# A change to a kernel

A Trainium2 kernel in Tile. Each change is traced through the code before it is run; then its result is given, and at the end why.

## The inputs

From the reference program:

~~~python
D_MODEL = 2048
BATCH = 1
SEQ = 256
DEPTH = 1
N_MEM = 256
D_MIX = D_MODEL
GROUP_W = D_MIX // 4
GLA_HEADS = 4
GLA_DV = GROUP_W // GLA_HEADS
GLA_DK = GLA_DV // 2
GLA_QK = GLA_HEADS * GLA_DK
GLA_V = GLA_HEADS * GLA_DV
GLA_RANK = 16
GLA_GATE_NORM = 16.0
GLA_CHUNK = 64
FNET_GROUPS = 4
FNET_CH = GROUP_W // FNET_GROUPS
HY_W = GROUP_W
HY_ORDER = 2
HY_BANDS = 16
HY_EMB = 2 * HY_BANDS + 1
HY_FFN = 64
HY_DECAY_SLOW = -math.log(1e-2) / 1.5
HY_DECAY_FAST = -math.log(1e-2) / 0.3
SC_W = GROUP_W
SHORT_W = 3
IN_SPLITS = (GLA_QK, GLA_QK, GLA_V, GLA_V, 2 * GLA_RANK, GROUP_W, 3 * HY_W, 3 * SC_W)
D_IN = 2 * GLA_QK + 2 * GLA_V + 2 * GLA_RANK + GROUP_W + 3 * HY_W + 3 * SC_W
XA_HEADS = 4
XA_HD = D_MODEL // XA_HEADS
D_FF = ((8 * D_MODEL // 3 + 255) // 256) * 256
EPS = 1e-6
DEPTH_2 = 2
CHUNK = 64
Q_BLOCK = 128
N_A = DEPTH_2 // 2
N_B = DEPTH_2 - N_A
CONV_E = D_MODEL
CONV_WIDTH = 31
DIFF_HEADS = 8
DIFF_HEAD_DIM = 128
DIFF_V = DIFF_HEADS * 2 * DIFF_HEAD_DIM
def setup_inputs(seed=0):
    out = dict(first_inputs(seed))
    for name, value in second_inputs(seed + 1).items():
        if name != "x":
            out[name + "_2"] = value
    return out
def setup_inputs(seed=0):
    import zlib
    import numpy as np
    out = dict(_drawn_inputs(seed))
    spreads = {}
    factors = {'gla_gk_b': 4.565,
     'gla_norm_g': 8.0,
     'hy_ffn_b1': 8.0,
     'hy_ffn_b2': 7.66,
     'hy_sin_freq': 8.0,
     'grp_norm_g': 3.203,
     'mem_norm_g': 8.0,
     'a_norm_g_2': 4.831,
     'a_dw_b_2': 2.892,
     'a_ln_g_2': 6.014,
     'a_ln_b_2': 6.394,
     'kv_norm_g_2': 5.857,
     'k_norm_g_2': 8.0,
     'b_norm_g_2': 6.071,
     'b_q_norm_g_2': 8.0,
     'b_subln_g_2': 8.0}
    for name, (base, spread) in spreads.items():
        noise = np.random.default_rng([zlib.crc32(name.encode()), seed]).standard_normal(out[name].shape)
        drawn = base * np.exp(spread * noise) if base else spread * noise
        out[name] = __import__('jax').numpy.asarray(drawn.astype(out[name].dtype))
    for name, factor in factors.items():
        out[name] = (out[name] * factor).astype(out[name].dtype)
    return out
~~~

## The kernel

This version passes the check below. Parts that the changes do not touch are left out, as marked.

~~~python
import math
from contextlib import ExitStack
import numpy as np
import concourse.bass as bass
import concourse.tile as tile
from concourse import mybir
from concourse._compat import with_exitstack
F32 = mybir.dt.float32
R32 = mybir.dt.float32r
I32 = mybir.dt.int32
AF = mybir.ActivationFunctionType
ALU = mybir.AluOpType
AX = mybir.AxisListType
P = 128
D = 2048
S = 256
DFF = 5632
EPS = 1e-6
TAPS = 31
NARROW = 2
LAM_INIT = 0.8 - 0.6 * math.exp(-0.3 * (2 - 1))
NEG = -3.0e38
IN_CHUNKS = (("hv", 2080), ("hx1", 2592), ("hx2", 3104), ("qk", 0), ("v", 512), ("g", 1024),
             ("f", 1568), ("sc", 4128), ("sh", 4640), ("sb", 3616))
LR0 = 1536
VEC = (("n0", 16), ("n1", 16), ("n2", 16), ("mem", 16), ("fin", 16), ("an", 16), ("kvn", 16), ("bn", 16),
       ("dwb", 16), ("lng", 16), ("lnb", 16), ("glag", 1), ("grp", 12), ("hyw", 36), ("scw", 12),
       ("kng", 1), ("qng", 1), ("subg", 2), ("hb1", 1), ("hb2", 1), ("hfr", 1), ("dww", TAPS * 16))
VOFF = {}
_o = 0
for _n, _c in VEC:
    VOFF[_n] = _o
    _o += _c
NVEC = _o
@with_exitstack
def two_block_kernel(ctx: ExitStack, tc: tile.TileContext, io: dict, dbg=None, stop=None):
    nc = tc.nc
    PS = bass.MemoryType.PSUM
    cpool = ctx.enter_context(tc.tile_pool(name="cpool", bufs=1))
    gpool = ctx.enter_context(tc.tile_pool(name="gpool", bufs=30))
    wpool = ctx.enter_context(tc.tile_pool(name="wpool", bufs=6))
    spool = ctx.enter_context(tc.tile_pool(name="spool", bufs=2))
    accp = ctx.enter_context(tc.tile_pool(name="accp", bufs=4, space=PS))
    auxp = ctx.enter_context(tc.tile_pool(name="auxp", bufs=4, space=PS))
    count = [0]
    def g(shape, dt=F32, name="g"):
        count[0] += 1
        return gpool.tile([P] + shape, dt, tag="g", name=f"{name}_{count[0]}")
    def small(shape, name, bufs=6):
        count[0] += 1
        return spool.tile([P] + shape, F32, tag=name, name=f"{name}_{count[0]}", bufs=bufs)
    def const(shape, name, dt=F32):
        return cpool.tile(shape, dt, tag=name, name=name)
    def act(out, in_, func=AF.Copy, **kw):
        nc.scalar.activation(out=out, in_=in_, func=func, **kw)
    def tt(out, a, b, op, eng=None):
        (eng or nc.vector).tensor_tensor(out=out, in0=a, in1=b, op=op)
    def stt(out, a, s, b, op0, op1):
        nc.vector.scalar_tensor_tensor(out=out, in0=a, scalar=s, in1=b, op0=op0, op1=op1)
    def ts(out, a, s1, op0, s2=None, op1=None):
        if op1 is None:
            nc.vector.tensor_scalar(out=out, in0=a, scalar1=s1, scalar2=None, op0=op0)
        else:
            nc.vector.tensor_scalar(out=out, in0=a, scalar1=s1, scalar2=s2, op0=op0, op1=op1)
    def mm(out, lhsT, rhs, start=True, stop=True):
        nc.tensor.matmul(out, lhsT=lhsT, rhs=rhs, start=start, stop=stop)
    def mm3(out, a, b, start=True, stop=True):
        mm(out, a[0], b[0], start, False)
        mm(out, a[0], b[1], False, False)
        mm(out, a[1], b[0], False, stop)
    def at_(pair, *idx):
        return tuple(x[idx] for x in pair)
    def tr(out, in_, n=P):
        nc.tensor.transpose(out, in_, ident[:n, :n])
    def rsqrt(out, t, name, pause=1):
        u = small(list(t.shape[1:]), "ru" + name)
        if pause:
            yield pause
        act(u, t, AF.Sqrt)
        if pause:
            yield pause
        nc.vector.reciprocal(out=out, in_=u)
        stt(u, out, -0.5, out, ALU.mult, ALU.mult)
        tt(u, u, t, ALU.mult)
        stt(out, u, 1.5, out, ALU.add, ALU.mult)
    def rstd(out, ss, n, name, pause=1):
        t = small(list(ss.shape[1:]), "rt" + name)
        ts(t, ss, 1.0 / n, ALU.mult, EPS, ALU.add)
        yield from rsqrt(out, t, name, pause)
    def sumsq(out, x):
        j = small([512], "junk", 1)
        act(j[:, : x.shape[-1]], x, AF.Square, accum_out=out)
    ident = const([P, P], "ident")
    vec = const([P, NVEC], "vec")
    negt = const([P, 2], "negt")
    ind = const([P, 2], "ind")
    hyw1 = const([33, 64], "hyw1")
    hyw2 = const([64, 64], "hyw2")
    ones = const([P, 1], "ones")
    neglam = const([P, 1], "neglam")
    ga = const([P, 16], "ga")
    r = {k: const([P, 2], "r_" + k) for k in ("x", "mem", "q", "qk", "f", "b")}
    r34 = const([P, 2, 2], "r_34")
    r["h3"], r["h34"] = r34[:, 0, :], r34[:, 1, :]
    def V(name, i=0, n=P):
        o = VOFF[name] + i
        return vec[:n, o : o + 1]
    tasks = []
    banks = [4]
    done = set()
    def spawn(gen, beside=False):
        tasks.append([gen, 0, beside])
    def take(n):
        while banks[0] < n:
            yield
        banks[0] -= n
        count[0] += 1
        return [auxp.tile([P, 512], F32, tag="aux", name=f"aux{count[0]}_{i}") for i in range(n)]
    def give(n):
        banks[0] += n
    def until(*names):
        while not all(n in done for n in names):
            yield
    def step():
        turns = 2 if "mixers" not in done else 3
        for t in list(tasks):
            if t[1] > 0:
                t[1] -= 1
                continue
            if t[2] and not turns:
                continue
            try:
                w = next(t[0])
                t[1] = (w or 1) - 1
                if w and t[2]:
                    turns -= 1
            except StopIteration:
                tasks.remove(t)
    LH = {}
    def transpose_chunk(ps, x):
        for b in range(2):
            pv = ps[b].rearrange("p (q t) -> p q t", q=2)
            for q in range(2):
                for t in range(2):
                    tr(pv[:, q, t * P : (t + 1) * P], x[:, t, (2 * b + q) * P : (2 * b + q + 1) * P])
    def split_from(name, j, srcs, gains=None):
        hi = g([4, S], R32, "hi")
        lo = g([4, S], R32, "lo")
        if gains is None:
            for b in range(2):
                h = hi[:, 2 * b : 2 * b + 2, :]
                act(h, srcs[b])
                tt(lo[:, 2 * b : 2 * b + 2, :], srcs[b], h.bitcast(F32), ALU.subtract)
        else:
            for k in range(4):
                src = srcs[k // 2][:, k % 2, :]
                act(hi[:, k, :], src, scale=gains[k])
                stt(lo[:, k, :], src, gains[k], hi[:, k, :].bitcast(F32), ALU.mult, ALU.subtract)
        LH[name, j] = (hi, lo)
    def parts_of(src, shape, name, gain=None, n=P):
        pair = g(shape, R32, name + "h"), g(shape, R32, name + "l")
        put_parts(pair, src, gain, n)
        return pair
    def put_parts(pair, src, gain=None, n=P):
        hi, lo = pair[0][:n], pair[1][:n]
        if gain is None:
            act(hi, src)
            tt(lo, src, hi.bitcast(F32), ALU.subtract)
        else:
            act(hi, src, scale=gain)
            stt(lo, src, gain, hi.bitcast(F32), ALU.mult, ALU.subtract)
    def halves(ps):
        return [p.rearrange("p (q t) -> p q t", q=2) for p in ps]
    def to_lhs(x, *targets):
        ps = yield from take(2)
        transpose_chunk(ps, x)
        for name, j, gains in targets:
            split_from(name, j, halves(ps), gains)
        give(2)
    units = []
    def chunk(lhs, w, kunits, done_cb, n=512):
        box = {}
        res = []
        for i, (j, u) in enumerate(kunits):
            res.append(dict(lhs=(lhs, j), w=w, u=u, box=box, first=i == 0, last=i == len(kunits) - 1,
                            cb=done_cb, n=n))
        return res
    def narrow(lhs, w, us, done_cb):
        box = {}
        return [dict(lhs=(lhs, 2 * i), w=w, u=u, box=box, first=i == 0, last=i == 1, cb=done_cb, n=256)
                for i, u in enumerate(us)]
    def pair_order(a, b):
        return a[:-1] + b[:-1] + a[-1:] + b[-1:]
    RAW, AHEAD = 3, 2
    WARM, ROWS0 = 14, 2
    CONV_STEP, LAG1, LAG2 = 13, 2, 2
    split_at = [0]
    dma_at = [0]
    raws = {}
    parts = {}
    def emit_dma(i):
        u = units[i]
        if i == 0:
            t = wpool.tile([P, 4, 512], F32, tag="raw", name="raw0", bufs=RAW)
            for h in range(2):
                nc.sync.dma_start(out=t[:, 2 * h : 2 * h + 2, :], in_=io[u["w"]][u["u"]][:, 2 * h : 2 * h + 2, :])
            raws[i] = t
            return
        if u["w"] == "lr":
            return
        t = wpool.tile([P, 4, 512], F32, tag="raw", name=f"raw{i}", bufs=RAW)
        nc.sync.dma_start(out=t, in_=io[u["w"]][u["u"]])
        raws[i] = t
    def emit_split(h):
        i, hf = divmod(h, 2)
        u = units[i]
        if dma_at[0] <= i:
            emit_dma(i)
            dma_at[0] = i + 1
        if u["w"] == "lr":
            if hf == 0:
                lrw = g([16, 32], name="lrw")
                nc.gpsimd.dma_start(out=lrw, in_=io["lrw"])
                ab = g([16, 2, 32], R32, name="lrs")
                act(ab[:, :, 0, :], lrw)
                tt(ab[:, :, 1, :], lrw, ab[:, :, 0, :].bitcast(F32), ALU.subtract)
                parts[i, 0] = ab
            return
        src = raws[i][:, 2 * hf : 2 * hf + 2, :]
        a = wpool.tile([P, 2, 512], R32, tag="wh", name=f"wh{h}")
        b = wpool.tile([P, 2, 512], R32, tag="wl", name=f"wl{h}")
        act(a, src)
        tt(b, src, a.bitcast(F32), ALU.subtract, u.get("eng"))
        parts[i, hf] = (a, b)
        if hf == 1:
            del raws[i]
    def ahead(h):
        h = min(h, 2 * len(units))
        while split_at[0] < h:
            emit_split(split_at[0])
            split_at[0] += 1
            i = split_at[0] // 2
            while dma_at[0] < min(i + RAW, len(units)):
                emit_dma(dma_at[0])
                dma_at[0] += 1
    def emit_mm(i, hf):
        u = units[i]
        box = u["box"]
        if u["first"] and hf == 0:
            box["ps"] = [accp.tile([P, 512], F32, tag="acc", name=f"acc{i}_{t}") for t in range(2)]
        ps = box["ps"]
        if u["w"] == "lr":
            if hf:
                return
            w = parts.pop((i, 0)).rearrange("p k a n -> p k (a n)")
            for k in range(16):
                for e, x in enumerate(LH["x", k // 4]):
                    mm(ps[0][:64, :S], w[:, k, :], x[:, k % 4, :], k + e == 0, k + e == 16)
            return
        wh, wl = parts.pop((i, hf))
        if u["n"] == 256:
            wh, wl = (w.rearrange("p k (a n) -> p (k a) n", a=2) for w in (wh, wl))
            ks = [(u["lhs"][1] + hf, q, q) for q in range(4)]
        else:
            ks = [(u["lhs"][1], 2 * hf + q, q) for q in range(2)]
        n = u["n"]
        for e, (j, k, q) in enumerate(ks):
            hi, lo = LH[u["lhs"][0], j]
            f = u["first"] and hf == 0 and e == 0
            l = u["last"] and hf == 1 and e == len(ks) - 1
            for t in range(2):
                o = ps[t][:, :n]
                a, b = hi[:, k, t * P : (t + 1) * P], lo[:, k, t * P : (t + 1) * P]
                mm(o, a, wh[:, q, :], f, False)
                mm(o, a, wl[:, q, :], False, False)
                mm(o, b, wh[:, q, :], False, l)
    def late(u):
        yield from until("r x")
        u["cb"](u["box"]["ps"])
    def run():
        for i, u in enumerate(units):
            l, j = u["lhs"]
            keys = [(l, j)] if u["n"] == 512 else [(l, j), (l, j + 1)] if u["n"] == 256 else [(l, k) for k in range(4)]
            n = 0
            while not all(k in LH for k in keys):
                step()
                n += 1
                assert n < 200, (keys, u["w"], i, [t[0].__name__ for t in tasks])
            for hf in range(2):
                emit_mm(i, hf)
                ahead(int(2 * i + hf + 1 + 2 * AHEAD))
            if u["last"]:
                if "r x" in done:
                    u["cb"](u["box"]["ps"])
                else:
                    spawn(late(u))
            step()
        n = 0
        while tasks:
            step()
            n += 1
            if stop is not None and n > 60:
                break
            assert n < 500, [t[0].__name__ for t in tasks]
    def scaled(ps, rr, func=AF.Copy, name="ev", n=512):
        o = g([2, n], name=name)
        for t in range(2):
            act(o[:, t, :], ps[t][:, :n], func, scale=rr[:, t : t + 1])
        return o
    X = {}
    MIX = {}
    def load_chunk(src, c, name):
        o = g([2, 512], name=name)
        nc.gpsimd.dma_start(out=o, in_=io[src].rearrange("(t p) d -> p t d", p=P)[:, :, c * 512 : (c + 1) * 512])
        return o
    class Rows:
        def __init__(self, key, eng):
            self.key, self.eng, self.acc = key, eng, None
        def add(self, raw):
            act(raw, raw, AF.Square)
            if self.acc is None:
                self.acc = raw
            else:
                tt(self.acc, self.acc, raw, ALU.add, self.eng)
        def finish(self):
            acc, key = self.acc, self.key
            for n in (2, 1):
                tt(acc[:, 0:n, :], acc[:, 0:n, :], acc[:, n : 2 * n, :], ALU.add, self.eng)
            yield 1
            (ps,) = yield from take(1)
            for t in range(2):
                mm(ps[:, t : t + 1], acc[:, 0, t * P : (t + 1) * P], ones)
            ss = small([2], "ss" + key, 1)
            nc.vector.tensor_copy(ss, ps[:, 0:2])
            give(1)
            yield from rstd(r[key], ss, D, key, 0 if key == "x" else 1)
            if key == "x":
                ts(r["qk"], r["x"], 0.125, ALU.mult)
                done.add("r x")
    def finish_stats(ss, out, n, key):
        s2 = small([2, 2], "s2" + key, 1)
        tt(s2, ss[:, 0:2, :], ss[:, 2:4, :], ALU.add)
        s1 = small([2], "s1" + key, 1)
        tt(s1, s2[:, 0, :], s2[:, 1, :], ALU.add)
        yield from rstd(out, s1, n, key)
    def load_rows(src, j, q=None):
        raw = g([4, S], name="raw" + src)
        (q or nc.gpsimd).dma_start(out=raw, in_=io[src][:, 4 * j : 4 * j + 4, :])
        return raw
    def operand(raw, name, gains, j):
        rv = raw.rearrange("p (a q) t -> p a q t", a=2)
        split_from(name, j, [rv[:, 0], rv[:, 1]], gains)
    def mem_operands():
        yield from until("in sc")
        rows = Rows("mem", nc.gpsimd)
        raws = [load_rows("memT", j) for j in range(2)]
        yield from until("in sh")
        for j in range(4):
            raw = raws.pop(0)
            operand(raw, "mem", [V("mem", 4 * j + k) for k in range(4)], j)
            rows.add(raw)
            if j < 2:
                raws.append(load_rows("memT", j + 2))
            yield 1
        yield from rows.finish()
    def mix_done(y, grp, gains):
        ss = small([2], "ssg%d" % grp, 1)
        for t in range(2):
            sumsq(ss[:, t : t + 1], y[:, t, :])
        yield 1
        rr = small([2], "rg%d" % grp, 1)
        yield from rstd(rr, ss, 512, "g%d" % grp)
        for t in range(2):
            act(y[:, t, :], y[:, t, :], scale=rr[:, t : t + 1])
        yield 1
        yield from to_lhs(y, ("mix", grp, gains))
    def short_conv(x, wname, wbase):
        ps = yield from take(2)
        transpose_chunk(ps, x)
        hv = halves(ps)
        y = g([4, S], name="scy")
        for k in range(4):
            w = [V(wname, (wbase + k) * 3 + j) for j in range(3)]
            src = hv[k // 2][:, k % 2, :]
            act(y[:, k, :], src, scale=w[1])
            stt(y[:, k, 1:S], src[:, 0 : S - 1], w[0], y[:, k, 1:S], ALU.mult, ALU.add)
            stt(y[:, k, 0 : S - 1], src[:, 1:S], w[2], y[:, k, 0 : S - 1], ALU.mult, ALU.add)
        give(2)
        yield 2
        ps = yield from take(2)
        for t in range(2):
            for k in range(4):
                tr(ps[t][:, k * P : (k + 1) * P], y[:, k, t * P : (t + 1) * P])
        return ps
    def hyena_short(i):
        n = ("hv", "hx1", "hx2")[i]
        yield 1
        ps = yield from short_conv(MIX.pop(n), "hyw", 4 * i)
        o = g([2, 512], name=n + "c")
        for t in range(2):
            act(o[:, t, :], ps[t])
        give(2)
        MIX[n + "c"] = o
        done.add(n + "c")
    def reduce_sin(out, x, n):
        k = g([S], name="sk")
        magic = 12582912.0
        ts(k[:n], x, 1.0 / (2 * math.pi), ALU.mult, magic, ALU.add)
        ts(k[:n], k[:n], magic, ALU.subtract)
        c1 = 6.28125
        c2 = float(np.float32(2 * math.pi - c1).view(np.uint32) & np.uint32(0xFFFFF000))
        c2 = float(np.array([int(c2)], np.uint32).view(np.float32)[0])
        c3 = 2 * math.pi - c1 - c2
        for c in (c1, c2, c3):
            stt(x, k[:n], -c, x, ALU.mult, ALU.add)
        lim = 3.1415925
        ts(x, x, lim, ALU.min, -lim, ALU.max)
        act(out, x, AF.Sin)
    def hyena_filter():
        def loaded(shape, name, src, n=P):
            raw = g(shape, name=name)
            nc.sync.dma_start(out=raw[:n], in_=src)
            yield 2
            return parts_of(raw[:n], shape, name, n=n)
        featT = g([S], name="featT")
        nc.sync.dma_start(out=featT[:33], in_=io["featT"])
        w3 = []
        for o in range(2):
            w3.append((yield from loaded([2, 512], "hyw3", io["hyw3"][:, o], 64)))
        hprev = None
        for layer in range(2):
            (ps,) = yield from take(1)
            if layer == 0:
                mm(ps[:64, :S], hyw1, featT[:33])
            else:
                mm(ps[:64, :S], hyw2, hprev[:64])
            x = g([S], name="sx")
            ts(x[:64], ps[:64, :S], V("hb1" if layer == 0 else "hb2", 0, 64), ALU.add, V("hfr", 0, 64), ALU.mult)
            give(1)
            h = g([S], name="sh")
            reduce_sin(h[:64], x[:64], 64)
            hprev = h
            yield 1
        hp = parts_of(hprev[:64], [S], "shp", n=64)
        fqs = g([2, 512], name="fq")
        fz = yield from loaded([2, 512], "fz", io["fz"])
        MIX["fz"] = fz
        for o in range(2):
            dec = g([2, 512], name="dec")
            nc.sync.dma_start(out=dec, in_=io["decay"][o : o + 1, :].partition_broadcast(P))
            sk = small([512], "skip", 1)
            nc.sync.dma_start(out=sk[0:1], in_=io["skip"][o : o + 1, :])
            yield 2
            act(dec, dec, AF.Abs)
            hh = [g([2, 512], name="hh%d" % d) for d in range(2)]
            for d in range(2):
                ps = yield from take(2)
                for t in range(2):
                    mm3(ps[t], at_(hp, slice(0, 64), slice(t * P, (t + 1) * P)), at_(w3[o], slice(0, 64), d))
                for t in range(2):
                    act(hh[d][:, t, :], dec[:, d, :], AF.Exp, scale=negt[:, t : t + 1])
                    tt(hh[d][:, t, :], ps[t], hh[d][:, t, :], ALU.mult)
                give(2)
                yield 1
            nc.vector.memset(hh[1][0:1, 0, :], 0.0)
            a = g([2, 512], name="fa")
            tt(a, hh[0], hh[1], ALU.add)
            tt(a[0:1, 0, :], a[0:1, 0, :], sk[0:1], ALU.add)
            tt(hh[1], hh[0], hh[1], ALU.subtract)
            ap = parts_of(a, [2, 512], "fa")
            yield 1
            dp = parts_of(hh[1], [2, 512], "fd")
            yield 1
            fre = g([2, 512], name="fre")
            fp = g([2, 512], name="fp")
            fq = fqs[:, o, :]
            def freq(ps, c0, x):
                for k in range(2):
                    mm3(ps, at_(fz, slice(None), k, slice(c0, c0 + P)), at_(x, slice(None), k), k == 0, k == 1)
            for b in range(2):
                ps = yield from take(2)
                freq(ps[0], b * P, ap)
                freq(ps[1], 256 + b * P, dp)
                act(fre[:, b, :], ps[0])
                act(fp[:, b, :], ps[1])
                if b == 0:
                    act(fq, ps[0])
                    nc.vector.memset(fp[0:1, 0, :], 0.0)
                give(2)
                yield 1
            (ps,) = yield from take(1)
            freq(ps, 256, ap)
            act(fq[0:1, :], ps[0:1, :])
            give(1)
            MIX["filt", o] = (fre, fp, fq)
            done.add("filt%d" % o)
            yield 1
            if o == 0:
                MIX["iz"] = yield from loaded([4, S], "iz", io["iz"])
                done.add("iz")
    def long_conv(z, o):
        fre, fp, fq = MIX.pop(("filt", o))
        fz = MIX["fz"]
        zp = parts_of(z, [2, 512], "z")
        yield from until("iz")
        iz = MIX["iz"]
        out = yield from take(2)
        yield 1
        for b in range(2):
            ps = yield from take(2)
            for q in range(2):
                for k in range(2):
                    mm3(ps[q], at_(fz, slice(None), k, slice(q * 256 + b * P, q * 256 + (b + 1) * P)),
                        at_(zp, slice(None), k), k == 0, k == 1)
            yr = g([2, 512], name="yraw")
            tmp = g([2, 512], name="ytmp")
            tt(yr[:, 0, :], ps[0], fre[:, b, :], ALU.mult)
            tt(yr[:, 1, :], ps[0], fp[:, b, :], ALU.mult)
            tt(tmp[:, 0, :], ps[1], fp[:, b, :], ALU.mult)
            tt(tmp[:, 1, :], ps[1], fq if b == 0 else fre[:, b, :], ALU.mult)
            give(2)
            tt(yr[:, 0, :], yr[:, 0, :], tmp[:, 0, :], ALU.subtract)
            tt(yr[:, 1, :], yr[:, 1, :], tmp[:, 1, :], ALU.add)
            yield 1
            yp = parts_of(yr, [2, 512], "yp")
            yield 1
            for t in range(2):
                for q in range(2):
                    mm3(out[t], at_(iz, slice(None), 2 * q + b, slice(t * P, (t + 1) * P)), at_(yp, slice(None), q),
                        b + q == 0, b + q == 2)
        return out
    def hyena():
        yield from until("hvc", "hx1c", "filt0")
        ps = yield from long_conv(MIX.pop("hvc"), 0)
        x1 = MIX.pop("hx1c")
        for t in range(2):
            tt(x1[:, t, :], ps[t], x1[:, t, :], ALU.mult)
        give(2)
        yield from until("hx2c", "filt1")
        ps = yield from long_conv(x1, 1)
        x2 = MIX.pop("hx2c")
        for t in range(2):
            tt(x2[:, t, :], ps[t], x2[:, t, :], ALU.mult)
        give(2)
        MIX.pop("fz")
        MIX.pop("iz")
        done.add("hyena")
        yield from mix_done(x2, 2, [V("grp", 4 + k) for k in range(4)])
    def gla():
        yield from until("gla in", "hyena")
        gl = g([8, P], name="gl")
        nc.sync.dma_start(out=gl, in_=io["gl"])
        gkw = g([2, 512], name="gkw")
        nc.sync.dma_start(out=gkw[:64, 0, :], in_=io["gkw"])
        nc.sync.dma_start(out=gkw[:, 1, :], in_=io["gkb"].partition_broadcast(P))
        yield 2
        glm, gmask = gl[:, 0:6], gl[:, 6:8]
        glr = g([6, P], R32, "glr")
        act(glr, glm)
        indr = small([2], "indr", 1).bitcast(R32)
        act(indr, ind)
        qk, v, sg, lr = (MIX.pop(k) for k in ("qk", "v", "g", "lr"))
        ps = yield from take(2)
        gk = g([2, 512], name="gk")
# ... lines 565 to 595 left out
        def times(kind, src, t):
            ev = e[kind][:, t, :].rearrange("p (h d k) -> p h d k", h=4, d=2)
            tt(ev, ev, src[:, t].unsqueeze(2).to_broadcast([P, 4, 2, 64]), ALU.mult)
        for t in range(2):
            gv = [x[:, t, :].rearrange("p (h d k) -> p h d k", h=4, d=2) for x in gp]
            for m in range(3):
# ... lines 602 to 611 left out
                elif m == 1:
                    act(e["eb"][:, t, :], ps, AF.Exp)
                    times("eb", q4, t)
                else:
                    act(e["el"][:, t, :], ps, AF.Exp)
                    times("el", k4, t)
# ... lines 618 to 620 left out
        def S_(n):
            return st[n // 2][:, n % 2, :]
# ... lines 623 to 723 left out
    def shortconv():
        p = MIX.pop("sp")
        yield 1
        ps = yield from short_conv(p, "scw", 0)
        y = g([2, 512], name="yd")
        for t in range(2):
            act(y[:, t, :], ps[t])
        give(2)
        yield from until("in sb")
        tt(y, y, MIX.pop("sb"), ALU.mult)
        yield 1
        yield from mix_done(y, 3, [V("grp", 8 + k) for k in range(4)])
    def in_done(name):
        def cb(ps):
            rx = r["x"]
            if name == "g":
                MIX[name] = scaled(ps, rx, AF.Silu, name)
                done.add("gla in")
            elif name == "qk":
                o = g([2, 512], name="qk")
# ... lines 744 to 751 left out
            elif name == "sh":
# ... lines 753 to 756 left out
                spawn(shortconv(), True)
            else:
                MIX[name] = scaled(ps, rx, name=name)
            if name in ("hv", "hx1", "hx2"):
                spawn(hyena_short(("hv", "hx1", "hx2").index(name)), True)
            if name == "f":
                spawn(fnet(), True)
            done.add("in " + name)
        return cb
    for c, (name, _) in enumerate(IN_CHUNKS):
        units += chunk("x", "w_in", [(j, 4 * c + j) for j in range(4)], in_done(name))
        if name == "qk":
            units += [dict(lhs=("x", 0), w="lr", u=0, box={}, first=True, last=True, cb=in_done("lr"), n=32)]
    KT, VM = {}, {}
    def key_done(h):
        def task(k):
            yield 1
            ps = yield from take(2)
            transpose_chunk(ps, k)
            o = g([4, S], name="KT")
            for b in range(2):
                act(o[:, 2 * b : 2 * b + 2, :], halves(ps)[b])
            give(2)
            KT[h] = o
        def cb(ps):
            spawn(task(scaled(ps, r["mem"], name="k")))
        return cb
    def val_done(h):
        def cb(ps):
            VM[h] = scaled(ps, r["mem"], name="VM")
        return cb
    for c in range(8):
        units += chunk("mem", "w_xkv", [(j, 4 * c + j) for j in range(4)], key_done(c) if c < 4 else val_done(c - 4))
    SSX = {}
    def residual(key, nxt, j):
        def task():
            yield 1
            for t in range(2):
                sumsq(SSX[key][:, j, t : t + 1], X[j][:, t, :])
            yield from to_lhs(X[j], *nxt(j))
            if j == 3:
                yield from finish_stats(SSX[key], r[key], D, key)
                if key == "q":
                    done.add("mixers")
                    ts(r["qk"], r["q"], 512 ** -0.5, ALU.mult)
        def cb(ps):
            if j == 0:
                SSX[key] = small([4, 2], "ss" + key, 1)
            for t in range(2):
                tt(X[j][:, t, :], X[j][:, t, :], ps[t], ALU.add)
            spawn(task())
        return cb
    def load_x():
        for c in range(4):
            X[c] = load_chunk("x", c, "X")
            yield 1
    def out_first(ps):
        pass
    MIXORD = (2, 1, 3, 0)
# ... lines 816 to 862 left out
    def q_done(h):
        def cb(ps):
            spawn(head(h, scaled(ps, r["qk"], name="q")))
        return cb
# ... lines 867 to 871 left out
    GU = {}
    def gate_done(j):
        def cb(ps):
            GU[j] = scaled(ps, r["f"], AF.Silu, "gate")
        return cb
    def up_done(j):
        def task():
            yield 1
            yield from to_lhs(GU.pop(j), ("act", j, None))
        def cb(ps):
            for t in range(2):
                stt(GU[j][:, t, :], ps[t], r["f"][:, t : t + 1], GU[j][:, t, :], ALU.mult, ALU.mult)
            spawn(task())
        return cb
    def gate_up(j):
        return (chunk("ff", "w_gate_up", [(k, 4 * j + k) for k in range(4)], gate_done(j))
                + chunk("ff", "w_gate_up", [(k, 4 * (11 + j) + k) for k in range(4)], up_done(j)))
    def add_only(c):
        def cb(ps):
            for t in range(2):
                tt(X[c][:, t, :], X[c][:, t, :], ps[t], ALU.add)
        return cb
# ... lines 894 to 919 left out
        def cb(ps):
            if c == 0:
                SSX["h3"] = small([4, 2], "ssh3", 1)
                SSX["h34"] = small([4, 2], "ssh34", 1)
            for t in range(2):
                tt(X[c][:, t, :], X[c][:, t, :], ps[t], ALU.add)
            spawn(task())
# ... lines 927 to 935 left out
    CV, ZT = {}, {}
    bst = small([2, 8, 6], "bst", 1)
    def a_done(c, n=512):
        def cb(ps):
            CV["a", c] = scaled(ps, r["h34"], name="a", n=n)
        return cb
    YQ = []
    conv_busy = [0]
    def conv_load(y, c0):
        (ps,) = yield from take(1)
        pv = ps.rearrange("p (q t) -> p q t", q=2)
        for q in range(2):
            for t in range(2):
                tr(pv[:, q, t * P : (t + 1) * P], y[:, t, c0 + q * P : c0 + (q + 1) * P])
        return pv
    def conv_feed():
        for i in range(8):
            while ("y", i) not in CV:
                yield
            if i < 2 * NARROW or i % 2 == 0:
                yield LAG1
            while len(YQ) > 1:
                yield 1
            y, c0 = CV.pop(("y", i))
            pv = yield from conv_load(y, c0)
            YQ.append((i // 2, i % 2, pv))
    def conv():
        left = CONV_STEP
        for n in range(8):
            while not YQ:
                yield 1
                left = CONV_STEP
# ... lines 968 to 973 left out
            for s in range(1, TAPS):
                for q in range(2):
                    if not left:
                        yield 1
                        left = CONV_STEP
# ... lines 979 to 985 left out
    def conv_back(c, half, acc):
        yield LAG2 if c + half < 4 else 1
        (ps,) = yield from take(1)
        if half == 0:
# ... lines 990 to 998 left out
        give(1)
        done.add("conv%d" % (2 * c + half))
    def b_done(c, n=512):
        def cb(ps):
            s = scaled(ps, r["h34"], AF.Sigmoid, "sig", n)
            a = CV.pop(("a", c))
            tt(a, a, s, ALU.mult)
            for i in range(n // 256):
                CV["y", c + i] = (a, 256 * i)
        return cb
    def z_done(c):
        def task(z):
            yield 1
            ps = yield from take(2)
            transpose_chunk(ps, z)
            o = g([4, S], name="zT")
            for b in range(2):
                act(o[:, 2 * b : 2 * b + 2, :], halves(ps)[b])
            give(2)
            ZT[c] = o
        def cb(ps):
            spawn(task(scaled(ps, r["h34"], AF.Silu, "z")))
        return cb
    def layer_norm():
        yield from until(*["conv%d" % c for c in range(8)])
        mv = small([2, 2], "mv", 1)
        for t in range(2):
# ... lines 1026 to 1033 left out
        for c in range(5):
            if c < 4:
# ... lines 1036 to 1040 left out
                give(2)
                while c not in ZT:
                    yield 1
                tt(o, o, ZT.pop(c), ALU.mult)
            if prev is not None:
                ov = prev.rearrange("p (a q) t -> p a q t", a=2)
                split_from("ao", c - 1, [ov[:, 0], ov[:, 1]])
# ... lines 1048 to 1059 left out
    def kvb(j):
        return [("kv", j, [V("kvn", 4 * j + k) for k in range(4)]), ("b", j, [V("bn", 4 * j + k) for k in range(4)])]
    for c in range(4):
        units += chunk("ao", "a_w_out", [(j, 4 * c + j) for j in range(4)], residual("b", kvb, c))
    KB, VB, QB, OB = {}, {}, {}, {}
    def lam():
        bl = g([2, 2, P], name="bl")
        nc.gpsimd.dma_start(out=bl, in_=io["lam"].partition_broadcast(P))
        yield 1
        tt(bl[:, :, 0, :], bl[:, :, 0, :], bl[:, :, 1, :], ALU.mult)
        s = small([2], "lams", 1)
        nc.vector.tensor_reduce(out=s, in_=bl[:, :, 0, :], axis=AX.X, op=ALU.add)
        act(s, s, AF.Exp)
        tt(neglam, s[:, 1:2], s[:, 0:1], ALU.subtract)
        ts(neglam, neglam, LAM_INIT, ALU.subtract)
    def qk_done(c, into, gain, scale):
        def task(x):
# ... lines 1077 to 1089 left out
            if into is QB:
                o = g([4, S], R32, "qTh"), g([4, S], R32, "qTl")
                for b in range(2):
                    put_parts(at_(o, slice(None), slice(2 * b, 2 * b + 2)), halves(ps)[b], gain)
            else:
                o = g([4, S], name="kT")
                for b in range(2):
# ... lines 1097 to 1101 left out
        def cb(ps):
            spawn(task(scaled(ps, r["b"], name="qk")), True)
        return cb
    def vb_done(c):
        def cb(ps):
            VB[c] = scaled(ps, r["b"], name="VB")
        return cb
    def diff_pair(c):
        q, k = QB.pop(c), parts_of(KB.pop(c), [4, S], "kp")
        o = g([2, 512], name="ob")
        left = [2]
        yield 1
        v = []
        spawn(diff_head(c, 0, q, k, v, o, left), True)
        yield 2
        spawn(diff_head(c, 1, q, k, v, o, left), True)
        v += parts_of(VB.pop(c), [2, 512], "vp")
    def diff_head(c, hh, q, k, v, o, left):
# ... lines 1120 to 1166 left out
        left[0] -= 1
        if not left[0]:
            OB[c] = o
    def zb_done(c):
        def task(z):
            while c not in OB:
                yield 1
            o = OB.pop(c)
            tt(o, o, z, ALU.mult)
            yield 1
            yield from to_lhs(o, ("bo", c, [V("subg", k % 2) for k in range(4)]))
        def cb(ps):
            spawn(task(scaled(ps, r["b"], AF.Silu, "zb")))
        return cb
# ... lines 1181 to 1188 left out
    def last_done(c):
        def cb(ps):
            ov = io["out"].rearrange("(t p) d -> p t d", p=P)
            for t in range(2):
                tt(X[c][:, t, :], X[c][:, t, :], ps[t], ALU.add)
                nc.sync.dma_start(out=ov[:, t, c * 512 : (c + 1) * 512], in_=X[c][:, t, :])
        return cb
    bo = [chunk("bo", "b_w_out", [(j, 4 * c + j) for j in range(4)], last_done(c)) for c in range(4)]
    units += pair_order(bo[0], bo[1]) + bo[2] + bo[3]
    def at(n, gen, beside=False):
        def later():
            yield n
            yield from gen
        spawn(later(), beside)
    if stop is not None:
        del units[stop:]
    with tc.manual_schedule():
# ... lines 1206 to 1210 left out
        wps = auxp.tile([P, 512], F32, tag="aux", name="warm")
# ... lines 1212 to 1224 left out
        def starts():
            nc.sync.dma_start(out=vec[:, n0 + 16 :], in_=io["vec"][:, n0 + 16 :])
            for t, n in ((ident, "ident"), (negt, "negt"), (ind, "ind"), (hyw1, "hyw1"), (hyw2, "hyw2")):
                nc.sync.dma_start(out=t, in_=io[n])
            rows = Rows("x", nc.vector)
            yield ROWS0
            for j in range(4):
                rows.add(xr[j])
                if j == 1:
                    yield 1
            yield from rows.finish()
            tt(ga, vec[:, VOFF["fin"] : VOFF["fin"] + 16], vec[:, VOFF["an"] : VOFF["an"] + 16], ALU.mult)
# ... lines 1237 to 1246 left out
        run()
        if dbg is not None:
            dbg(locals())
def _units(w, cols=None):
    k, n = w.shape
    return np.ascontiguousarray(
        w.reshape(k // 512, 4, P, n // 512, 512).transpose(3, 0, 2, 1, 4)).reshape(-1, P, 4, 512)
def _col(v):
    return v.reshape(-1, P).T
# ... lines 1256 to 1291 left out
def _arrays(inp):
    a = {k: np.asarray(v) for k, v in inp.items()}
    o = {}
    x, mem = a["x"][0], a["mem"][0]
    o["x"], o["mem"] = x, mem
    for n, v in (("xT", x), ("memT", mem)):
        o[n] = np.ascontiguousarray(v.T.reshape(16, P, S).transpose(1, 0, 2))
    w = a["w_in"][0]
# ... lines 1300 to 1310 left out
    def put(name, v):
        vec[: v.shape[0], VOFF[name] : VOFF[name] + v.shape[1]] = v
    ng = a["norm_g"][0]
    for i in range(3):
        put("n%d" % i, _col(ng[i]))
    for n, k in (("mem", "mem_norm_g"), ("fin", "final_norm_g"), ("an", "a_norm_g_2"), ("kvn", "kv_norm_g_2"),
                 ("bn", "b_norm_g_2"), ("dwb", "a_dw_b_2"), ("lng", "a_ln_g_2"), ("lnb", "a_ln_b_2"),
                 ("glag", "gla_norm_g"), ("grp", "grp_norm_g"), ("kng", "k_norm_g_2"), ("qng", "b_q_norm_g_2"),
# ... lines 1319 to 1341 left out
def kernel(**inputs):
    import concourse.bacc as _bacc
    from concourse.bass_utils import run_bass_kernel_spmd as _run
    arrays = _arrays(inputs)
    nc = _bacc.Bacc("TRN2", target_bir_lowering=False, num_devices=1)
    io = {n: nc.dram_tensor(f"in_{n}_dram", v.shape, mybir.dt.from_np(v.dtype), kind="ExternalInput").ap()
          for n, v in arrays.items()}
    io["out"] = nc.dram_tensor("out_0_dram", (S, D), F32, kind="ExternalOutput").ap()
    with tile.TileContext(nc) as tc:
        two_block_kernel(tc, io)
    r = _run(nc, [{f"in_{n}_dram": v for n, v in arrays.items()}], core_ids=[0])
    return r.results[0]["out_0_dram"].reshape(1, S, D)
~~~

## The check

Each version is built for the chip and then run in the instruction-level simulator with its race detector on. The run must end, and the outputs must be finite and agree with the reference within bounds. A version can fail by a data race, a semaphore race, a deadlock, NaN or inf, wrong values, a read of memory that it has not written, or a refusal by the build. The simulator fills memory that was never written with NaN and refuses most reads of bytes that still belong to an earlier tile. Tile gives a tile its slot at its first write; tiles of one tag take their slots in the order in which the code first writes them, while other ready work may be reordered; a deadlock over slots is found when the kernel is built. The race detector takes semaphore waits and drains, with what follows from them, as order. Queue order serves between TensorE's matmuls and transposes, except in the row-tile case below; on another engine it does not order a compute instruction's write after an earlier compute instruction's read, whatever the distance. It also counts as data races, when nothing orders them, two engines on one PSUM bank and 32-partition quadrant, reads included; two matmuls from different row tiles of one tiling mode into one bank and quadrant; and two Pool instructions in which different Q7 cores both read or both write the same 16 partitions, the cores being counted from each operand's start partition. A wait on an engine's compute instruction covers its earlier compute instructions. Most reads of SBUF or PSUM bytes last written under another tensor's name are refused, padding included.

## Change 1, to the kernel above

~~~diff
--- before.py
+++ after.py
@@ -192,6 +192,7 @@
     def pair_order(a, b):
         return a[:-1] + b[:-1] + a[-1:] + b[-1:]
     RAW, AHEAD = 3, 2
+    MEMY = (1, 1)
     WARM, ROWS0 = 14, 2
     CONV_STEP, LAG1, LAG2 = 13, 2, 2
     split_at = [0]
@@ -275,7 +276,7 @@
                 mm(o, a, wl[:, q, :], False, False)
                 mm(o, b, wh[:, q, :], False, l)
     def late(u):
-        yield from until("r x")
+        yield from until("r " + u["lhs"][0])
         u["cb"](u["box"]["ps"])
     def run():
         for i, u in enumerate(units):
@@ -290,7 +291,7 @@
                 emit_mm(i, hf)
                 ahead(int(2 * i + hf + 1 + 2 * AHEAD))
             if u["last"]:
-                if "r x" in done:
+                if l not in ("x", "mem") or "r " + l in done:
                     u["cb"](u["box"]["ps"])
                 else:
                     spawn(late(u))
@@ -326,7 +327,7 @@
             acc, key = self.acc, self.key
             for n in (2, 1):
                 tt(acc[:, 0:n, :], acc[:, 0:n, :], acc[:, n : 2 * n, :], ALU.add, self.eng)
-            yield 1
+            yield 1 if key == "x" else MEMY[1]
             (ps,) = yield from take(1)
             for t in range(2):
                 mm(ps[:, t : t + 1], acc[:, 0, t * P : (t + 1) * P], ones)
@@ -336,7 +337,7 @@
             yield from rstd(r[key], ss, D, key, 0 if key == "x" else 1)
             if key == "x":
                 ts(r["qk"], r["x"], 0.125, ALU.mult)
-                done.add("r x")
+            done.add("r " + key)
     def finish_stats(ss, out, n, key):
         s2 = small([2, 2], "s2" + key, 1)
         tt(s2, ss[:, 0:2, :], ss[:, 2:4, :], ALU.add)
@@ -361,7 +362,7 @@
             rows.add(raw)
             if j < 2:
                 raws.append(load_rows("memT", j + 2))
-            yield 1
+            yield MEMY[0]
         yield from rows.finish()
     def mix_done(y, grp, gains):
         ss = small([2], "ssg%d" % grp, 1)
~~~

### Trace

1. The hunks, in order.
   - `MEMY = (1, 1)`: a Python tuple, no buffer.
   - `late`: the awaited name becomes `"r " + u["lhs"][0]`.
   - `run`: the test for an immediate callback becomes `l not in ("x", "mem") or "r " + l in done`.
   - `Rows.finish`: the pause becomes `1 if key == "x" else MEMY[1]`.
   - `Rows.finish`: `done.add("r " + key)` leaves the `if`.
   - `mem_operands`: `yield MEMY[0]`.
   No tile, tag, shape or instruction is added. Only emission order can alter.

2. Pauses. `yield 1 if key == "x" else MEMY[1]` parses as `yield (1 if ... else 1)`, so it yields 1 for both keys. `yield MEMY[0]` yields 1. In `step`, `t[1] = (w or 1) - 1` is 0 both before and after. These two hunks leave the schedule as it was. `MEMY` is bound in the enclosing function before `run()` drives any generator, so the closures find it.

3. Names. Which keys does `Rows` get? The printed calls are `Rows("x", nc.vector)` and `Rows("mem", nc.gpsimd)`. Now `done` gains "r x" and "r mem". `lhs` names on x units are "x", "lr" included (`lhs=("x", 0)`), and on memory units "mem". The strings match exactly. No printed `until` names "r mem" elsewhere.

4. Units with other lhs ("mix", "ff", "ao", "kv", "b", "bo", "act" among them). Before, they were immediate if "r x" was in done; now always. Could one run its callback before `r["x"]` exists? "mix" operands come from `mix_done` and `gla`, downstream of MIX entries, which the x callbacks write only after "r x". Later names derive from X after mixing. So "r x" is in done at each, and the order is unchanged. `late` is spawned only for x and mem, so it never awaits "r ff".

5. x units. The condition reduces to `"r x" in done`, and `late` awaits "r x". `finish` adds "r x" after `rstd` and `ts(r["qk"], ...)`, as before.

6. mem units. Before: "r x" was done, so `key_done` called `scaled(ps, r["mem"])` at once. `rows.finish()` comes after the fourth operand: yield 1, `take(1)`, then `rstd` with pause 1 twice. Now the callback waits until `r["mem"]` has been emitted. If the first key chunk ended before that, the old code would read `r_mem` unwritten, which the passing version evidently does not. So either the flag is already set when chunk 0 ends and nothing changes, or `late` is spawned.

7. Follow `late` anyway. Chunk 0 needs ("mem",0..3); LH("mem",3) is set by `operand` in iteration j=3, followed by `rows.add`, `yield 1`. In `run`, unit 3 starts once the key exists, emits its matmuls, then tests the flag before `step()`. If operands arrive just in time, the finish still needs about four further steps: the add tree, the pause, the bank, two `rsqrt` pauses. The flag would then be absent at unit 3's end. In the old code that would be an emission of `act(... scale=rr[:, t])` before the write of `r_mem`, a read of unwritten memory. Since the base passes, operands were early enough, or chunk ends were later than the finish. The order of memory units against "in sc"/"in sh" supports this: `mem_operands` starts after "in sh", with the whole "sb" chunk of four units, each with a `step()`, still between.

8. Count it. "sh" callback, then `step()`: j=0. sb unit 0: j=1; unit 1: j=2; unit 2: j=3; unit 3: add tree. Unless other units precede, mem unit 0: `take`, `rstd` to the first pause; unit 1: the sqrt; unit 2: the tail and `done.add`. Unit 3's callback finds "r mem". An auxiliary bank shortage could delay `take(1)`, and then `late` guards it.

9. If deferred, does the accumulator rotation hold? Tag "acc" has four bufs, two per chunk. Chunk 1 takes the other two; chunk 2 needs chunk 0's released, its first write after the late callback's reads in emission. The window is four to eight steps. A delay longer than that would emit a write before the readers of the old tile and could deadlock, if those readers stand behind work that waits for that write; the shown finish needs only about three steps plus a bank wait. `take` is polled each step, and holders release within a few steps.

10. Deadlock in Python: could `late` wait for ever? `finish` always reaches `done.add`; `late` for mem has no part in it, nor does finish await KT or VM. Consumers of KT and VM lie in `head`, left out; if `late` fires a step later, a direct `VM.pop` might miss, but q units come after eight mem chunks and the mix output.

11. Slots of tag "g" (30): a deferred `scaled` allocates later, no more tiles. Race check: `r_mem` is written by VectorE and read by ScalarE, and Tile derives that dependency from emission order, which is now safer. The Trainium skill tells that VectorE reads after writes need semaphores; Tile issues them.

12. Weighing: the riskiest access is `scaled(ps, r["mem"])`, closed by `done.add("r " + key)` standing after the `yield from rstd(r[key], ...)`. By count the emitted schedule is the same or nearly the same as before. What remains is a bank wait stretching past two chunks, which seems remote. The forecast is a pass.

Verdict before the run: it passes the check (chance of passing: 95 in 100).

### Result

The version passed the check.

## Why change 1 passed

A near version read memory that it had not written, or went out of bounds:

~~~text
RuntimeError: Attempt to read data for sbuf tensor r_mem_83 (id: 16) accessed memory that's uninitialized
~~~

From that version to this one:

~~~diff
--- before.py
+++ after.py
@@ -193,5 +193,5 @@
         return a[:-1] + b[:-1] + a[-1:] + b[-1:]
     RAW, AHEAD = 3, 2
-    MEMY = (2, 2)
+    MEMY = (1, 1)
     WARM, ROWS0 = 14, 2
     CONV_STEP, LAG1, LAG2 = 13, 2, 2
@@ -277,5 +277,5 @@
                 mm(o, b, wh[:, q, :], False, l)
     def late(u):
-        yield from until("r x")
+        yield from until("r " + u["lhs"][0])
         u["cb"](u["box"]["ps"])
     def run():
@@ -292,5 +292,5 @@
                 ahead(int(2 * i + hf + 1 + 2 * AHEAD))
             if u["last"]:
-                if "r x" in done:
+                if l not in ("x", "mem") or "r " + l in done:
                     u["cb"](u["box"]["ps"])
                 else:
@@ -338,5 +338,5 @@
             if key == "x":
                 ts(r["qk"], r["x"], 0.125, ALU.mult)
-                done.add("r x")
+            done.add("r " + key)
     def finish_stats(ss, out, n, key):
         s2 = small([2, 2], "s2" + key, 1)
~~~

The weakest place is the first `key_done` callback, which emits `act(o[:, t, :], ps[t][:, :n], func, scale=rr[:, t : t + 1])` with `rr = r["mem"]`. That tile is written only at the end of `rstd(r[key], ss, D, key, ...)`, inside a task that advances one `step()` at a time beside the units. Tile derives dependencies from the order in which the code emits instructions, so a read emitted before its write has no producer to wait for.

The near version paused `MEMY = (2, 2)` and tested only `"r x" in done`, which `Rows.finish` for key "x" had long made true. Its message names the result: `r_mem_83` read uninitialized. Likely the reader is a `scaled` activation for a memory chunk; the message does not name the instruction.

Four hunks, the pauses and the three of the guard, separate that version from this one. The pauses return to 1, which restores the emission order of the passing kernel. And `if l not in ("x", "mem") or "r " + l in done:`, with `late` awaiting `"r " + u["lhs"][0]` and `done.add("r " + key)` after `rstd`, defers the callback until the write is emitted. Either the pauses or the guard would keep the read behind the write; the guard with pauses of 2 is not run here. The rule comes from the check and the message: memory must be written before it is read.

On a chip. No chip run of this version is shown, and a pass in the simulator leaves that open.

The trace in hindsight. The forecast was right. Step 2 decided it: both pauses evaluate to 1, so the schedule stays that of the passing kernel. Step 6 adds the guard that would hold otherwise.

Step 9 is loose: "four to eight steps" was not counted out, and the deadlock it describes is not run. Step 8's count is hedged with "Unless other units precede", and the narrow slack it found fits the near version's failure once the pauses double. Step 10 rests on the left-out `head`, and step 4 on left-out callbacks of `in_done`.

The pass settles the doubts about `late` and slots for these pauses only.

To carry over. When a change retimes cooperative tasks that emit instructions, check that each consumer is still emitted after its own producer's write; a flag set after that write ensures it, a flag of another operand does not.
